# A change to a kernel

A Trainium2 kernel in raw Bass. Each change is traced through the code before it is run; then its result is given, and at the end why.

## The inputs

From the reference program:

~~~python
D_MODEL = 1024
BATCH = 1
SEQ = 1024
DEPTH = 2
CTX_LEN = 256
GRID_W = 64
NORM_EPS = 1e-6
N_MOD = 6
MIX_WIDTH = D_MODEL
SC_WIDTH = MIX_WIDTH // 2
SC_CONV = 3
SC_PAD_LEFT = 1
GLA_HEADS = 4
GLA_VALUE = MIX_WIDTH // 2
GLA_DV = GLA_VALUE // GLA_HEADS
GLA_DK = GLA_DV // 2
GLA_KEY = GLA_HEADS * GLA_DK
GLA_RANK = 16
GLA_TAU = 16.0
GLA_CHUNK = 64
EVEN_SIZES = (SC_WIDTH, SC_WIDTH, SC_WIDTH, GLA_KEY, GLA_VALUE)
EVEN_KV_SIZES = (GLA_KEY, GLA_VALUE, GLA_RANK, GLA_RANK)
EVEN_KV_START = 3 * SC_WIDTH + GLA_KEY + GLA_VALUE
EVEN_IN = EVEN_KV_START + GLA_KEY + GLA_VALUE + 2 * GLA_RANK
EVEN_OUT = SC_WIDTH + GLA_VALUE
LRU_WIDTH = MIX_WIDTH // 2
LRU_HEADS = 4
LRU_HEAD_DIM = LRU_WIDTH // LRU_HEADS
LRU_CONV = 4
LRU_PAD_LEFT = 2
LRU_C = 8.0
SG_WIDTH = MIX_WIDTH // 2
SG_GROUPS = 4
SG_GROUP_DIM = SG_WIDTH // SG_GROUPS
SG_CHUNK = 128
ODD_SIZES = (LRU_WIDTH, LRU_WIDTH, SG_WIDTH, SG_WIDTH)
ODD_IN = 2 * LRU_WIDTH + 2 * SG_WIDTH
N_EXPERTS = 16
~~~

The reference program's inputs, by name, type and shape:

~~~text
x: float32 [1, 1024, 1024]
c: float32 [1, 1024]
ctx: float32 [1, 256, 1024]
c_ctx: float32 [1024]
ada_w: float32 [2, 1024, 6144]
ada_b: float32 [2, 6144]
norm_mix_g: float32 [2, 1024]
norm_ffn_g: float32 [2, 1024]
norm_final_g: float32 [1024]
ev_w_in: float32 [1, 1024, 3104]
ev_conv_w: float32 [1, 3, 512]
ev_conv_b: float32 [1, 512]
ev_decay_up: float32 [1, 2, 16, 256]
ev_decay_b: float32 [1, 2, 256]
ev_norm_g: float32 [1, 512]
ev_w_out: float32 [1, 1024, 1024]
od_w_in: float32 [1, 1024, 2048]
od_conv_w: float32 [1, 4, 512]
od_conv_b: float32 [1, 512]
od_gate_a_w: float32 [1, 2, 4, 128, 128]
od_gate_a_b: float32 [1, 2, 512]
od_gate_x_w: float32 [1, 2, 4, 128, 128]
od_gate_x_b: float32 [1, 2, 512]
od_lambda: float32 [1, 2, 512]
od_sg_norm_g: float32 [1, 512]
od_sg_w: float32 [1, 4, 128, 128]
od_sg_b: float32 [1, 4, 128]
od_w_out: float32 [1, 1024, 1024]
moe_router: float32 [2, 1024, 16]
moe_w_gate: float32 [2, 16, 1024, 1024]
moe_w_up: float32 [2, 16, 1024, 1024]
moe_w_down: float32 [2, 16, 1024, 1024]
~~~

## The kernel

This version passes the check below. Parts that the changes do not touch are left out, as marked.

~~~python
from contextlib import ExitStack
import concourse.bass as bass
from concourse import mybir
F32 = mybir.dt.float32
F32R = mybir.dt.float32r
U32 = mybir.dt.uint32
ALU = mybir.AluOpType
ACT = mybir.ActivationFunctionType
AXX = mybir.AxisListType.X
P = 128
D = 1024
KC = D // P
TL = 8
TC = 2
NT = TL + TC
T = NT * P
LAT = TL * P
CTX = TC * P
BANK = 512
# ... lines 20 to 28 left out
NE = 16
# ... lines 30 to 33 left out
PIECE = 1024
E_BG, E_CG, E_XA, E_Q, E_G, E_K, E_V, E_LR = 0, 512, 1024, 1536, 1792, 2304, 2560, 3072
O_XB, O_GB, O_U, O_V = 0, 512, 1024, 1536
VEC = {}
# ... lines 38 to 41 left out
    VEC[_name] = _row
    _row += _n
NVEC = _row
def build(nc, I, out):
    ctx = ExitStack()
    with ctx:
# ... lines 48 to 57 left out
        vcol = sb("vcol", P)
# ... lines 59 to 71 left out
        gbS = bc[:, :].rearrange("p (c t) -> p c t", c=4)
# ... lines 73 to 75 left out
        router = sb("router", KC * NE)
# ... lines 77 to 80 left out
        vmv = sb("vmv", 2 * TL)
        vsd = sb("vsd", 2 * TL)
# ... lines 83 to 86 left out
        R_H, R_Hr = sb_twice("R_H", KC * T)
        R_C, R_Cr = sb_twice("R_C", KC * T)
        R_M, R_Mr = sb_twice("R_M", 15360)
        R_W, R_Wr = sb_twice("R_W", 11264)
        def tokens_of(region, k, c0, cn):
            if c0 < LAT:
                return region[:, LAT * k + c0:LAT * k + c0 + cn]
            return region[:, KC * LAT + CTX * k + c0 - LAT:KC * LAT + CTX * k + c0 - LAT + cn]
# ... lines 95 to 103 left out
        whigh = [R_Wr[:, a:a + PIECE] for a in high_at]
        wlow = [R_Wr[:, a:a + PIECE] for a in raw_at]
# ... lines 106 to 109 left out
        cat = R_C[:, :].rearrange("p (k t) -> p k t", k=KC)
# ... lines 111 to 115 left out
        TMP = [R_W[:, 6144 + T * i:6144 + T * (i + 1)] for i in range(4)]
        wout = R_W[:, 0:8192].rearrange("p (k n) -> p k n", k=KC)
        XB = [R_W[:, 8192 + D * i:8192 + D * (i + 1)] for i in range(2)]
        XN = R_W[:, 10240:11264]
        whi_out = R_Hr[:, 0:8192].rearrange("p (k n) -> p k n", k=KC)
        wlo_out = R_Wr[:, 0:8192].rearrange("p (k n) -> p k n", k=KC)
        cathi = [R_Mr[:, 12288 + D * i:12288 + D * (i + 1)].rearrange("p (k t) -> p k t", k=KC) for i in range(2)]
        hN = [R_H[:, 8192 + D * i:8192 + D * (i + 1)].rearrange("p (k t) -> p k t", k=KC) for i in range(2)]
        diag = [[R_H[:, 8192 + D * i:8192 + D * (i + 1)] for i in range(2)], [R_M[:, D * i:D * (i + 1)] for i in range(2)]]
        ktok = R_H[:, 0:2560].rearrange("p (t r d) -> p t r d", t=NT, r=2)
        SIN = R_H[:, 2560:7680].rearrange("p (r c e) -> p r c e", r=2, c=NCH)
        attS = R_H[:, 7680:9728].rearrange("p (b r n) -> p b r n", b=2, r=2)
        TST = R_H[:, 9728:10240].rearrange("p (r b e) -> p r b e", r=2, b=2)
        SQ = [R_W[:, 8192 + 512 * i:8192 + 512 * (i + 1)] for i in range(2)]
        RS = [R_W[:, 9216 + 512 * i:9216 + 512 * (i + 1)] for i in range(2)]
        XC = R_M[:, 0:5120].rearrange("p (c t) -> p c t", c=4)
        HL = R_M[:, 5120:9216].rearrange("p (c t) -> p c t", c=4)
# ... lines 133 to 140 stand in the diff
        affT = R_M[:, 14336:14336 + LAT // 2]
        raw = [R_M[:, UNIT * s:UNIT * (s + 1)] for s in range(7)] + [R_H[:, 0:UNIT]]
        wlo = [R_Hr[:, UNIT * s:UNIT * (s + 1)] for s in range(1, 5)]
# ... lines 144 to 163 left out
        ps = ctx.enter_context(nc.psum_tensor("ps", [P, 8, BANK], F32))
        def wide(s, n):
            return ps[:, 3 * s:3 * s + 3, :].rearrange("p b n -> p (b n)")[:, 0:n]
# ... lines 167 to 181 left out
        even_units = [("lr", E_LR + 2 * RANK - P, 0), ("k0", E_K, 1), ("k1", E_K + P, 2), ("v3", E_V + 3 * P, 3),
                      ("v0", E_V, 0), ("v1", E_V + P, 1), ("v2", E_V + 2 * P, 2)]
        even_late = [(n, h + i, c + (h + i) * P) for h in (0, 2) for n, c in (("cg", E_CG), ("xa", E_XA), ("bg", E_BG)) for i in range(2)]
# ... lines 185 to 193 stand in the diff
        slot_of = [s for _, _, s in units]
        n_in_slot = [slot_of[:i + 1].count(slot_of[i]) + (len(range(slot_of[i], N_LATE, WS)) if i >= n_even else 0)
                     for i in range(len(units))]
        previous = [max([j for j in range(i) if slot_of[j] == slot_of[i]], default=None) for i in range(len(units))]
# ... lines 198 to 201 left out
        def gap_ada(i, part):
            group, place = i // 6, 2 * (i % 6) + part
            if place < KC:
# ... lines 205 to 219 stand in the diff
        for j in jobs:
            for e in emptied:
                emptied[e].append(emptied[e][-1] + (j[3] == e))
        job_at = {j[:2] + (i >= n_even_jobs,): i for i, j in enumerate(jobs)}
# ... lines 224 to 231 left out
        weight_low_done = sem("weight_low_done")
        h_high_done = sem("h_high_done")
        h_low_done = sem("h_low_done")
# ... lines 235 to 252 left out
        vector_own = sem("vector_own")
# ... lines 254 to 260 left out
        h_written_by_vector = sem("h_written_by_vector")
        h_written_by_scalar = sem("h_written_by_scalar")
        job_done = sem("job_done")
        job_emptied_by_scalar = sem("job_emptied_by_scalar")
# ... lines 265 to 286 left out
        mixed_high_done = sem("mixed_high_done")
        mixed_low_done = sem("mixed_low_done")
# ... lines 289 to 294 left out
        recurrent_part_done = sem("recurrent_part_done")
        spatial_gate_applied = sem("spatial_gate_applied")
        lru_item_done = sem("lru_item_done")
# ... lines 298 to 330 left out
        odd_weights_loaded = sem("odd_weights_loaded")
# ... lines 332 to 335 left out
        v_normed = sem("v_normed")
        v_statistics_done = sem("v_statistics_done")
        v_deviation_done = sem("v_deviation_done")
        spatial_mixed = sem("spatial_mixed")
# ... lines 340 to 348 left out
        logits_done = sem("logits_done")
# ... lines 350 to 357 left out
        class Chain:
            def __init__(self, eng, s):
                self.eng, self.s, self.n = eng, s, 0
            def mark(self, ins):
                self.n += 1
                ins.then_inc(self.s, 1)
                return self.n
            def do(self, ins):
                self.eng.wait_ge(self.s, self.mark(ins))
# ... lines 367 to 388 left out
        for i, (name, _, _) in enumerate(units):
            if name in ("v0", "v1", "v2", "v3"):
                used_when.append((v_tile_done, NT if name in ("v0", "v1") else 2 * NT))
            elif name in ("w0", "w1", "w2", "w3"):
                used_when.append((v_tile_done, 2 * NT + (TL if name in ("w0", "w1") else 2 * TL)))
            else:
                kind = ("lr", 0) if name == "lr" else (name[:-1], int(name[-1]))
                used_when.append((job_done, job_at[kind + (i >= n_even,)] + 1))
        SPLIT = [(0, BANK), (BANK, BANK), (2 * BANK, T - 2 * BANK)]
# ... lines 398 to 442 left out
        def act_late_ada(act):
            act.wait_ge(projected, NT)
            for a in LATE:
# ... lines 446 to 450 left out
                nc.scalar.copy(late_cols[a - 4], ps[:, 7 - 2 * (a - 4), :]).then_inc(late_columns_copied, 1)
# ... lines 452 to 460 left out
        def banks_free(pe, j):
            if j >= 2:
                if emptied["act"][j - 1]:
# ... lines 464 to 470 stand in the diff
            wh = whigh[slot_of[u]].rearrange("p (k n) -> p k n", k=KC)
            wl = wlow[slot_of[u]].rearrange("p (k n) -> p k n", k=KC)
            for part, (c0, cn) in enumerate(SPLIT):
                if c0 >= n:
# ... lines 475 to 482 stand in the diff
                if part < 2 and beside is not None:
                    what, at = gap_ada(beside, part)
                    if what == "unit":
                        if at == N_FIRST:
                            pe.wait_ge(v_tile_copied, 2 * NT)
                        ada(pe, at)
# ... lines 489 to 494 stand in the diff
            for k in range(KC):
                xh, xl = tokens_of(R_Hr, k, t * P, P), tokens_of(R_Cr, k, t * P, P)
# ... lines 497 to 510 left out
            ada_rows(pe, 0)
# ... lines 512 to 519 stand in the diff
                banks_free(pe, j)
                for c0, cn in SPLIT:
                    ins = pe.matmul(wide(j % 2, T)[:, c0:c0 + cn], decup[96:128, pd * P:(pd + 1) * P],
                                    lrT[96:128, c0:c0 + cn], start=True, stop=True)
                ins.then_inc(job_done, 1)
# ... lines 525 to 527 left out
            for x in range(2 * NT):
                half, t = divmod(x, NT)
                if t == 0:
                    pe.wait_ge(weight_low_done, max(index["v0"], index["v1"]) + 1 if half == 0 else index["v2"] + 1)
# ... lines 532 to 539 left out
        def pe_gla(pe):
            pe.wait_ge(constants_made, N_CONST)
            for p in range(2):
                pe.wait_ge(keys_decayed, p + 1)
                for g in range(5):
                    n = 5 * p + g
                    if p == 0 and g == 0:
                        pe.wait_ge(job_emptied_by_scalar, emptied["act"][n_even_jobs])
                        pe.wait_ge(job_emptied_by_vector, emptied["dve"][n_even_jobs])
# ... lines 549 to 630 left out
        def pe_wout(pe, l):
            nt = NT if l == 0 else TL
            n0 = norm0["ffn0"] if l == 0 else norm0["ffn1"]
            r0 = 0 if l == 0 else NT
            if l == 1:
                pe.wait_ge(job_emptied_by_scalar, emptied["act"][len(jobs)])
# ... lines 637 to 639 left out
            pe.wait_ge(wout_loaded[1], 16 * (l + 1))
            if l == 0:
# ... lines 642 to 648 stand in the diff
                        pe.wait_ge(residual_added, r0 + i - 1)
                    pe.wait_ge(mixed_high_done, r0 + i + 1)
                    pe.wait_ge(mixed_low_done, r0 + i + 1)
# ... lines 652 to 664 left out
                if 2 <= i <= nt + 1:
# ... lines 666 to 669 left out
                        pe.wait_ge(lowrank_weights_loaded, 32 + 16 * (l + 1))
                    else:
                        pe.wait_ge(logit_exps_done, r0 + t)
                    for k in range(KC):
                        ins = pe.matmul(ps[:, 2, 0:NE], hN[t % 2][:, k, :], router[:, k * NE:(k + 1) * NE],
                                        start=(k == 0), stop=(k == KC - 1))
                    ins.then_inc(logits_done, 1)
                if i >= 3:
                    t = i - 3
# ... lines 679 to 688 left out
        def act_root(act, n):
            b = n % 2
            act.wait_ge(squares_summed, n + 1)
            nc.scalar.activation(st[:, 4 * b + 1:4 * b + 2], st[:, 4 * b:4 * b + 1], ACT.Sqrt,
                                 bias=epsc[:, 0:1], scale=1.0 / D).then_inc(root_taken, 1)
# ... lines 694 to 698 left out
        def act_blocks(act, n, l, t, bank):
            act.wait_ge(normed_transposed, n + 1)
            if t >= 2:
                act.wait_ge(logits_done, NT * l + t - 1)
            for k in range(KC // 2, KC):
                sc_, sh_ = columns(l, 1, k, t)
                ins = nc.scalar.activation(hN[t % 2][:, k, :], ps[:, bank + k // 4, (k % 4) * P:(k % 4 + 1) * P],
                                           ACT.Identity, bias=sh_, scale=sc_)
            ins.then_inc(h_written_by_scalar, 1)
        def dve_blocks(dve, n, l, t, bank):
            dve.wait_ge(normed_transposed, n + 1)
            if t >= 2:
                dve.wait_ge(logits_done, NT * l + t - 1)
            for k in range(KC // 2):
                sc_, sh_ = columns(l, 1, k, t)
                ins = nc.vector.tensor_scalar(hN[t % 2][:, k, :],
                                              ps[:, bank + k // 4, (k % 4) * P:(k % 4 + 1) * P], sc_, sh_,
                                              ALU.mult, ALU.add)
            ins.then_inc(h_written_by_vector, 1)
        def act_normed_out(act, n, t, bank):
            act.wait_ge(normed_transposed, n + 1)
            nc.scalar.copy(tile_of(R_C, 4, t), ps[:, bank + 1, :].rearrange("p (k t) -> p k t", k=4)).then_inc(
                h_written_by_scalar, 1)
        def dve_normed_out(dve, n, t, bank):
            dve.wait_ge(normed_transposed, n + 1)
            nc.vector.tensor_copy(tile_of(R_C, 0, t), ps[:, bank, :].rearrange("p (k t) -> p k t", k=4)).then_inc(
                h_written_by_vector, 1)
        MODULATED = [(c0, cn, k) for c0, cn in SPLIT for k in range(KC)]
# ... lines 727 to 747 left out
        def dve_h_rest(dve, full, c0, cn, k):
            dve.wait_ge(vector_own, full)
            nc.vector.tensor_tensor(tokens_of(R_Cr, k, c0, cn), tokens_of(R_C, k, c0, cn), tokens_of(R_Hr, k, c0, cn),
                                    ALU.subtract).then_inc(h_low_done, 1)
        def act_weight_high(act, u):
            act.wait_ge(unit_loaded[slot_of[u]], 16 * n_in_slot[u])
            nc.scalar.copy(whigh[slot_of[u]], wraw[slot_of[u]]).then_inc(weight_high_done, 1)
        def dve_weight_low(dve, u):
            dve.wait_ge(weight_high_done, u + 1)
            nc.vector.tensor_tensor(wlow[slot_of[u]], wraw[slot_of[u]], whigh[slot_of[u]],
                                    ALU.subtract).then_inc(weight_low_done, 1)
# ... lines 759 to 774 left out
        def dve_ada_columns(dve, a):
# ... lines 776 to 784 left out
            for w in range(2):
                src = columns_.rearrange("p (j q r) -> p r q j", j=4, q=4)[:, w]
# ... lines 787 to 790 left out
            if g in (0, 2):
                w_, blk, v0 = (0, 8, VEC["mix_g"]) if g == 0 else (1, 32, VEC["ffn_g"])
# ... lines 793 to 800 left out
        def act_even_job(act, own, j):
            kind, b, n, who = jobs[j]
# ... lines 803 to 841 left out
        def dve_even_job(dve, own, j):
            kind, b, n, who = jobs[j]
# ... lines 844 to 854 left out
            w0 = VEC["ev_conv_w"] + b
# ... lines 856 to 995 left out
        def dve_gates(dve, own, l, ne):
            if l == 1:
                dve.wait_ge(job_done, len(jobs))
# ... lines 999 to 1012 left out
            for c in range(4):
# ... lines 1014 to 1016 left out
                nc.vector.tensor_tensor(wlo_out[:, 2 * c:2 * c + 2, :], wout[:, 2 * c:2 * c + 2, :],
                                        whi_out[:, 2 * c:2 * c + 2, :], ALU.subtract).then_inc(wout_low_done, 1)
        def act_weights_high(act, l, c):
            act.wait_ge(wout_loaded[c // 3], 16 * (l + 1))
            if c == 0:
                if l == 0:
                    act.wait_ge(outputs_done, 10)
                else:
# ... lines 1025 to 1047 stand in the diff
                if m < 2:
                    act_weights_high(act, l, m)
                if l == 1:
                    act.wait_ge(recurrent_part_done, 1)
# ... lines 1052 to 1054 left out
        def dve_wout(dve, own, l):
            nt, n0, r0 = (NT, norm0["ffn0"], 0) if l == 0 else (TL, norm0["ffn1"], NT)
            ne = 64 + NE if l == 0 else 32 + NE
            dve_gates(dve, own, l, ne)
            for i in range(nt + 3):
                if i + 1 < nt:
                    dve_tile_low(dve, l, i + 1)
                if i < nt:
# ... lines 1063 to 1068 left out
                    nc.vector.tensor_tensor(XB[n % 2], XB[n % 2], y, ALU.add).then_inc(residual_added, 1)
                if 1 <= i <= nt:
                    dve_blocks(dve, n0 + i - 1, l, i - 1, 0)
                if 2 <= i <= nt + 1:
                    t, b = i - 2, 16 + 4 * (i % 2)
                    dve.wait_ge(logits_done, r0 + t + 1)
# ... lines 1075 to 1084 left out
                if i >= 3:
                    t = i - 3
                    dve.wait_ge(affinities_transposed, r0 + t + 1)
                    part, col = 32 * (t // (TL // 2)), (t % (TL // 2)) * P
# ... lines 1089 to 1117 left out
        def act_wout(act, own, l):
            nt, n0, r0 = (NT, norm0["ffn0"], 0) if l == 0 else (TL, norm0["ffn1"], NT)
# ... lines 1120 to 1144 left out
        def sp_wout(sp, l):
            nt, n0, r0 = (NT, norm0["ffn0"], 0) if l == 0 else (TL, norm0["ffn1"], NT)
            w = (I["ev_w_out"] if l == 0 else I["od_w_out"]).rearrange("l (k p) n -> (l p) k n", p=P)
            if l == 0:
                sp.wait_ge(job_done, n_even_jobs)
# ... lines 1150 to 1153 left out
            else:
                sp.wait_ge(job_done, len(jobs))
                sp.wait_ge(v_tile_done, 2 * NT + 2 * TL)
                sp.dma_start(wout[:, 0:6, :], w[:, 0:6, :]).then_inc(wout_loaded[0], 16)
                sp.wait_ge(lru_item_done, 8)
# ... lines 1159 to 1165 stand in the diff
                    if i >= 2:
                        sp.wait_ge(tile_stored[n % 2], 16 * xst_count[n - 2])
# ... lines 1168 to 1171 left out
                if i >= 1:
                    t, n = i - 1, n0 + i - 1
                    sp.wait_ge(residual_added, r0 + t + 1)
# ... lines 1175 to 1182 stand in the diff
        def act_square(act, n):
            if not before_mixer(n):
# ... lines 1185 to 1220 left out
        def load_first_unit(sp, l, u):
            w = (I["moe_w_gate"], I["moe_w_up"])[u // 4].rearrange("l e (j k p) n -> (l e j) p k n", j=4, p=P)
            sp.dma_start(raw[u].rearrange("p (k n) -> p k n", k=2), w[4 * NE * l + u % 4]).then_inc(raw_slot_loaded[u], 16)
        def sp_moe(sp, l):
# ... lines 1225 to 1227 left out
            def load(m, e, e2, odd):
                u, slot = first_unit(l, m, e, odd)
                for j in range(4):
# ... lines 1231 to 1240 left out
                    src = w[m][(n0 + e) * 4 + j] if isinstance(e, int) else \
# ... lines 1242 to 1250 left out
        def pe_moe(pe, l):
            n0 = NE * l
            C = CAPC if l == 0 else 0
            def unit(m, e, e2, odd, j, lo, hi, bank):
# ... lines 1255 to 1257 left out
                wh, wl = (x[j].rearrange("p (k n) -> p k n", k=2) for x in (whi, wlo))
# ... lines 1259 to 1354 left out
        def act_moe(act, l):
            n0 = NE * l
            C = CAPC if l == 0 else 0
# ... lines 1358 to 1445 left out
        def dve_moe(dve, l):
            n0 = NE * l
            C = CAPC if l == 0 else 0
# ... lines 1449 to 1489 left out
            def step(e2, odd):
# ... lines 1491 to 1532 left out
                if C:
                    src = ps[:, 7, 0:8 * C].rearrange("p (k h t) -> p h k t", k=4, h=2)
# ... lines 1535 to 1569 left out
        def pool_moe(pool, l):
            n0 = NE * l
            C = CAPC if l == 0 else 0
# ... lines 1573 to 1591 left out
            def scatter(count, first):
# ... lines 1593 to 1605 left out
                if C:
# ... lines 1607 to 1609 left out
                    pool.indirect_dma_start(out=xres, out_offset=bass.IndirectOffsetOnAxis(ap=gidx[0:C, 3:4], axis=0),
                                            in_=outc[0:C, :], in_offset=None, compute_op=ALU.add).then_inc(context_rows_scattered, 16)
# ... lines 1612 to 1637 left out
        def act_final(act):
            n0 = norm0["final"]
            act.wait_ge(rows_scattered, 16 * 2 * NE)
            for t in range(TL):
                q = 32 + 4 * t
                act.wait_ge(tile_in_loaded[t], 16 * 3)
                nc.scalar.activation(XN, FB[t], ACT.Square, accum_out=st[:, q:q + 1]).then_inc(squares_summed, 1)
                act.wait_ge(squares_summed, n0 + t + 1)
# ... lines 1646 to 1652 stand in the diff
                own.do(nc.vector.reciprocal(st[:, q + 2:q + 3], st[:, q + 1:q + 2]))
                nc.vector.scalar_tensor_tensor(out=FB[t], in0=FB[t], scalar=st[:, q + 2:q + 3], in1=bc[:, 3 * D:4 * D],
                                               op0=ALU.mult, op1=ALU.mult).then_inc(final_tile_done, 1)
        def pe_odd(pe):
# ... lines 1657 to 1659 left out
            pe.wait_ge(odd_weights_loaded, 64)
# ... lines 1661 to 1667 left out
            for kind, b in odd_order:
                if kind in ("ga", "gx"):
# ... lines 1670 to 1678 left out
                    ins.then_inc(job_done, 1)
                    j += 1
                elif kind == "v":
                    half, t = divmod(b, TL)
                    if t == 0:
                        pe.wait_ge(weight_low_done, index["w1" if half == 0 else "w3"] + 1)
# ... lines 1685 to 1707 stand in the diff
                    tile_in(act, n)
                    act_square(act, n)
                    act_root(act, n)
# ... lines 1711 to 1724 stand in the diff
                    nc.scalar.activation(vln[:, t, 256 * half:256 * half + 256], ps[:, 6 + b % 2, 0:256],
                                         ACT.Gelu_apprx_tanh).then_inc(v_gelu_done, 1)
# ... lines 1727 to 1734 left out
                act.wait_ge(job_done, j + 1)
                w = wide(j % 2, jobs[j][2])
                if kind == "xb":
                    nc.scalar.copy(TMP[b], w).then_inc(job_emptied_by_scalar, 1)
                elif kind in ("gb", "u"):
                    nc.scalar.activation(uS[b] if kind == "u" else gbS[:, b, :], w, ACT.Gelu_apprx_tanh).then_inc(job_emptied_by_scalar, 1)
                else:
                    c, d = b // 2, b % 2
                    x = 1 if kind == "gx" else 0
                    v0 = VEC["gate_x_b" if x else "gate_a_b"] + 4 * d + c
                    if b >= 1:
                        act.wait_ge(lru_item_done, b)
                    else:
                        act.wait_ge(odd_conv_done, 4)
                    nc.scalar.activation(TMP[x], w, ACT.Sigmoid, bias=vcol[:, v0:v0 + 1]).then_inc(job_emptied_by_scalar, 1)
                    if x:
                        m = 4 * d + c
                        act.wait_ge(job_emptied_by_scalar, emptied["act"][j + 1])
# ... lines 1753 to 1755 left out
                        act.wait_ge(lru_square_done, b + 1)
# ... lines 1757 to 1775 stand in the diff
                    for i, (a, z) in groups.items():
                        if b == TL + z - 1:
                            for t in range(a, z):
                                dve.wait_ge(v_gelu_done, TL + t + 1)
                                ins = nc.vector.bn_stats(vst[:, 6 * t:6 * t + 6], vln[:, t, :])
                            own.do(ins)
                            for t in range(a, z):
# ... lines 1783 to 1795 stand in the diff
                    tap = [vcol[:, w0 + 4 * i:w0 + 4 * i + 1] for i in range(4)]
                    own.do(nc.vector.tensor_scalar(XC[:, b, :], TMP[b], tap[2],
                                                   vcol[:, VEC["od_conv_b"] + b:VEC["od_conv_b"] + b + 1],
# ... lines 1799 to 1810 left out
                elif kind == "gx":
                    c, d = b // 2, b % 2
                    dve.wait_ge(job_emptied_by_scalar, emptied["act"][j + 1])
# ... lines 1814 to 1822 left out
                    if d == 0:
                        own.do(nc.vector.tensor_tensor_scan(h[:, LAT:T], TMP[0][:, LAT:T], TMP[1][:, LAT:T], 0.0,
                                                            ALU.mult, ALU.add))
                        nc.vector.tensor_tensor_scan(HL[:, c, :], TMP[0][:, 0:LAT], TMP[1][:, 0:LAT], h[:, T - 1:T],
                                                     ALU.mult, ALU.add).then_inc(lru_item_done, 1)
                    else:
                        rev = slice(None, None, -1)
                        own.do(nc.vector.tensor_tensor_scan(h[:, LAT:T][:, rev], TMP[0][:, LAT:T][:, rev],
                                                            TMP[1][:, LAT:T][:, rev], 0.0, ALU.mult, ALU.add))
                        own.do(nc.vector.tensor_tensor_scan(h[:, 0:LAT][:, rev], TMP[0][:, 0:LAT][:, rev],
# ... lines 1833 to 1861 stand in the diff
            own.do(pool.memset(ident[:, :], 0.0))
            pool.affine_select(out=ident[:, :], in_=ident[:, :], compare_op=ALU.not_equal, fill=1.0, base=0,
# ... lines 1864 to 1887 left out
        def _(sp):
# ... lines 1889 to 1898 left out
            for name, src, rows in small:
                sp.dma_start(vrow[VEC[name]:VEC[name] + rows, :],
                             flat(src).rearrange("(r n) -> r n", n=P)).then_inc(small_vectors_loaded, 16)
            sp.dma_start(adab_row[0:96, :], flat(I["ada_b"]).rearrange("(r n) -> r n", n=P)).then_inc(small_vectors_loaded, 16)
# ... lines 1903 to 1909 left out
            for d in range(2):
                sp.dma_start(decup[96 + RANK * d:96 + RANK * (d + 1), 256 * d:256 * (d + 1)], I["ev_decay_up"][0, d]).then_inc(lowrank_weights_loaded, 16)
# ... lines 1912 to 1930 left out
            for name in ("xb0", "xb1", "xb2"):
                load_unit(index[name])
            sp.wait_ge(rows_scattered, 16 * NE)
            sp.wait_ge(context_rows_scattered, 16 * NE)
# ... lines 1935 to 1941 stand in the diff
                load_unit(u)
# ... lines 1943 to 1956 left out
        def _(act):
# ... lines 1958 to 1962 left out
            for w, name in enumerate(("c", "c_ctx")):
                nc.scalar.activation(s3[:, :, w], vcol[:, VEC[name]:VEC[name] + KC], ACT.Silu).then_inc(cond_silu_done, 1)
# ... lines 1965 to 2077 left out
~~~

## The check

Each version is built for the chip and then run in the instruction-level simulator with its race detector on. The run must end, and the outputs must be finite and agree with the reference within bounds. A version can fail by a data race, a semaphore race, a deadlock, NaN or inf, wrong values, a read of memory that it has not written, or a refusal by the build. The simulator fills memory that was never written with NaN and refuses most reads of bytes that still belong to an earlier tile.

## Change 1, to the kernel above

~~~diff
--- before.py
+++ after.py
@@ -133,8 +133,8 @@
         vln = R_M[:, 9216:13312].rearrange("p (t n) -> p t n", t=TL)
         sgw = R_M[:, 13312:13824].rearrange("p (g n) -> p g n", g=4)
         sgwT = R_M[:, 13824:14336].rearrange("p (g n) -> p g n", g=4)
-        sgb = R_M[:, 14848:15360].rearrange("p (g n) -> p g n", g=4)
-        cat1 = R_C[:, 0:8192].rearrange("p (k t) -> p k t", k=KC)
+        sgain = R_M[:, 14848:15360]
+        sgb = R_M[:, 14336:14848].rearrange("p (g n) -> p g n", g=4)
         catlo = [R_Cr[:, :].rearrange("p (k t) -> p k t", k=KC), R_Cr[:, 0:8192].rearrange("p (k t) -> p k t", k=KC)]
         gatew = [R_M[:, a:a + 512].rearrange("p (x d j) -> p x d j", x=2, d=2) for a in (14336, 13312)]
         uS = [R_H[:, 8192:9216], R_H[:, 9216:10240], R_C[:, 8192:9216], R_C[:, 9216:10240]]
@@ -185,9 +185,9 @@
         even_late += [("g", i, E_G + i * P) for i in range(4)] + [("q", i, E_Q + i * P) for i in range(2)]
         even_units += [(f"{n}{b}", col, i % 3) for i, (n, b, col) in enumerate(even_late)]
         odd_units = [("xb0", O_XB, 0), ("xb1", O_XB + P, 1), ("xb2", O_XB + 2 * P, 2), ("xb3", O_XB + 3 * P, 0),
-                     ("w0", O_V, 1), ("w1", O_V + P, 2), ("gb0", O_GB, 0), ("w2", O_V + 2 * P, 1), ("w3", O_V + 3 * P, 2),
-                     ("gb1", O_GB + P, 0), ("gb2", O_GB + 2 * P, 1), ("gb3", O_GB + 3 * P, 2),
-                     ("u0", O_U, 0), ("u1", O_U + P, 1), ("u2", O_U + 2 * P, 2), ("u3", O_U + 3 * P, 0)]
+                     ("w0", O_V, 1), ("w1", O_V + P, 2), ("gb0", O_GB, 0), ("gb1", O_GB + P, 0), ("gb2", O_GB + 2 * P, 0),
+                     ("gb3", O_GB + 3 * P, 0), ("w2", O_V + 2 * P, 1), ("w3", O_V + 3 * P, 2),
+                     ("u0", O_U, 0), ("u1", O_U + P, 0), ("u2", O_U + 2 * P, 1), ("u3", O_U + 3 * P, 2)]
         n_even = len(even_units)
         units = even_units + odd_units
         index = {name: i for i, (name, _, _) in enumerate(units)}
@@ -205,15 +205,15 @@
                 return "unit", N_FIRST + KC * group + place
             return ("rows", 1 + group) if place == 9 else (None, None)
         odd_order = [("xb", c) for c in range(4)]
-        fill = [[("v", i) for i in range(6)], [("v", 6), ("v", 7), ("gb", 0)],
-                [("v", i) for i in range(8, 14)], [("v", 14), ("v", 15), ("gb", 1)],
-                [("gb", 2)], [("gb", 3), ("u", 0)], [("u", 1)], [("u", 2), ("u", 3)]]
+        fill = [[("gb", 0)] + [("v", i) for i in (0, 1, 2)], [("gb", 1)] + [("v", i) for i in (3, 4, 5)],
+                [("gb", 2)] + [("v", i) for i in (6, 7)], [("gb", 3)] + [("v", i) for i in (8, 9, 10)],
+                [("u", 0)] + [("v", i) for i in (11, 12, 13)], [("u", 1)] + [("v", i) for i in (14, 15)],
+                [("u", 2)] + [("mix", t) for t in range(TL)], [("u", 3)]]
         for it in range(8):
             odd_order += [("ga", it), ("gx", it)] + fill[it]
-        split_behind = {("xb", 0): ["xb3"], ("xb", 1): ["w0"], ("xb", 2): ["w1"], ("xb", 3): ["gb0"], ("v", 7): ["w2", "w3"],
-                        ("gb", 0): ["gb1"], ("v", 15): ["gb2", "gb3"], ("gb", 1): ["u0"], ("gb", 2): ["u1"],
-                        ("gb", 3): ["u2"], ("u", 0): ["u3"]}
-        odd_jobs = [(k, i, T if k in ("xb", "ga", "gx") else LAT, "act") for k, i in odd_order if k != "v"]
+        split_behind = {("xb", 1): ["xb3", "w0"], ("xb", 2): ["w1"], ("xb", 3): ["gb0"], ("v", 2): ["gb1"], ("v", 5): ["gb2"],
+                        ("v", 7): ["gb3"], ("ga", 3): ["w2", "w3"], ("v", 10): ["u0"], ("v", 13): ["u1"], ("ga", 6): ["u2", "u3"]}
+        odd_jobs = [(k, i, T if k in ("xb", "ga", "gx") else LAT, "act") for k, i in odd_order if k not in ("v", "mix")]
         jobs = even_jobs + odd_jobs
         n_even_jobs = len(even_jobs)
         emptied = {"act": [0], "dve": [0]}
@@ -464,7 +464,7 @@
                     pe.wait_ge(job_emptied_by_scalar, emptied["act"][j - 1])
                 if emptied["dve"][j - 1]:
                     pe.wait_ge(job_emptied_by_vector, emptied["dve"][j - 1])
-        def job(pe, j, u, h_from=None, beside=None):
+        def job(pe, j, u, beside=None):
             n = jobs[j][2]
             banks_free(pe, j)
             pe.wait_ge(weight_low_done, u + 1)
@@ -475,8 +475,6 @@
                     break
                 o = wide(j % 2, n)[:, c0:c0 + cn]
                 for k in range(KC):
-                    if h_from is not None:
-                        pe.wait_ge(h_low_done, h_from + KC * part + k + 1)
                     pe.matmul(o, wh[:, k, :], tokens_of(R_Hr, k, c0, cn), start=(k == 0), stop=False)
                     pe.matmul(o, wh[:, k, :], tokens_of(R_Cr, k, c0, cn), start=False, stop=False)
                     ins = pe.matmul(o, wl[:, k, :], tokens_of(R_Hr, k, c0, cn), start=False, stop=(k == KC - 1))
@@ -489,6 +487,22 @@
                     elif what == "rows":
                         ada_rows(pe, at)
             ins.then_inc(job_done, 1)
+        def job_pair(pe, j, u, h_from):
+            banks_free(pe, j)
+            banks_free(pe, j + 1)
+            pe.wait_ge(weight_low_done, u + 2)
+            for part, (c0, cn) in enumerate(SPLIT):
+                for k in range(KC):
+                    pe.wait_ge(h_low_done, h_from + KC * part + k + 1)
+                    for x in range(2):
+                        o = wide((j + x) % 2, T)[:, c0:c0 + cn]
+                        wh = whigh[slot_of[u + x]].rearrange("p (k n) -> p k n", k=KC)
+                        wl = wlow[slot_of[u + x]].rearrange("p (k n) -> p k n", k=KC)
+                        pe.matmul(o, wh[:, k, :], tokens_of(R_Hr, k, c0, cn), start=(k == 0), stop=False)
+                        pe.matmul(o, wl[:, k, :], tokens_of(R_Hr, k, c0, cn), start=False, stop=False)
+                        ins = pe.matmul(o, wh[:, k, :], tokens_of(R_Cr, k, c0, cn), start=False, stop=(k == KC - 1))
+                        if part == len(SPLIT) - 1 and k == KC - 1:
+                            ins.then_inc(job_done, 1)
         def v_tile(pe, x, t, s):
             vh, vl = pair_of(high_at, s), pair_of(raw_at, s)
             o = ps[:, 6 + x % 2, 0:256].rearrange("p (u n) -> p u n", u=2)
@@ -512,8 +526,8 @@
         def pe_even(pe):
             pe.wait_ge(h_written_by_vector, NT)
             pe.wait_ge(h_written_by_scalar, NT)
-            for j in range(3):
-                job(pe, j, j, h_from=0 if j == 0 else None)
+            job_pair(pe, 0, 0, 0)
+            job(pe, 2, 2)
             j = 3
             pe.wait_ge(lowrank_weights_loaded, 32)
             for pd in range(4):
@@ -642,7 +656,7 @@
                 pe.wait_ge(outputs_scaled, 10)
             else:
                 pe.wait_ge(recurrent_part_done, 1)
-                pe.wait_ge(spatial_gate_applied, TL)
+                pe.wait_ge(spatial_gate_applied, TL + 4)
             for i in range(nt + 3):
                 if i < nt:
                     if i >= 2:
@@ -1025,23 +1039,30 @@
                     act.wait_ge(job_done, len(jobs))
                     act.wait_ge(v_tile_done, 2 * NT + 2 * TL)
             nc.scalar.copy(whi_out[:, 2 * c:2 * c + 2, :], wout[:, 2 * c:2 * c + 2, :]).then_inc(wout_high_done, 1)
+        def mixed_tile(l, i):
+            if l == 0:
+                return [(0, KC, cat[:, :, i * P:(i + 1) * P])]
+            return [(0, 4, HL[:, :, i * P:(i + 1) * P])] + \
+                   [(k, k + 2, region[:, KC * LAT:KC * T].rearrange("p (g t) -> p g t", g=2)[:, :, i * P:(i + 1) * P])
+                    for k, region in ((4, R_H), (6, R_C))]
         def act_tile_high(act, l, i):
-            src = (cat, cat1)[l]
             if i == 0:
                 if l == 0:
                     act.wait_ge(outputs_scaled, 10)
                     act.wait_ge(features_reloaded, 32)
                 else:
                     act.wait_ge(recurrent_part_done, 1)
-                    act.wait_ge(spatial_gate_applied, TL)
+                    act.wait_ge(spatial_gate_applied, TL + 4)
             if i >= 2:
                 act.wait_ge(projected, NT * l + i - 1)
-            nc.scalar.copy(cathi[i % 2], src[:, :, i * P:(i + 1) * P]).then_inc(mixed_high_done, 1)
+            for k0, k1, src in mixed_tile(l, i):
+                ins = nc.scalar.copy(cathi[i % 2][:, k0:k1, :], src)
+            ins.then_inc(mixed_high_done, 1)
         def dve_tile_low(dve, l, i):
-            src = (cat, cat1)[l]
             dve.wait_ge(mixed_high_done, NT * l + i + 1)
-            nc.vector.tensor_tensor(catlo[l][:, :, i * P:(i + 1) * P], src[:, :, i * P:(i + 1) * P], cathi[i % 2],
-                                    ALU.subtract).then_inc(mixed_low_done, 1)
+            for k0, k1, src in mixed_tile(l, i):
+                ins = nc.vector.tensor_tensor(catlo[l][:, k0:k1, i * P:(i + 1) * P], src, cathi[i % 2][:, k0:k1, :], ALU.subtract)
+            ins.then_inc(mixed_low_done, 1)
         def act_gates(act, l):
             for m, (row, _, _) in enumerate(gate_rows(l)):
                 n = (0 if l == 0 else 4) + m
@@ -1159,7 +1180,7 @@
                 sp.dma_start(wout[:, 6:8, :], w[:, 6:8, :]).then_inc(wout_loaded[1], 16)
             sl, sc_ = (x_rows, c_rows) if l == 0 else (xres, xres)
             if l == 1:
-                sp.wait_ge(spatial_gate_applied, TL)
+                sp.wait_ge(spatial_gate_applied, TL + 4)
             for i in range(nt + 1):
                 if i < nt:
                     n = n0 + i
@@ -1175,8 +1196,14 @@
                     sp.dma_start(xres[t * P:(t + 1) * P, :], XB[n % 2]).then_inc(tile_stored[n % 2], 16)
                     sp.wait_ge(tile_normed, n + 1)
                     sp.dma_start(xnd[t * P:(t + 1) * P, :], XN).then_inc(normed_stored, 16)
-                if 1 <= i <= 6:
+                if l == 0 and 1 <= i <= 6:
                     load_first_unit(sp, l, i - 1)
+                if l == 1 and 1 <= i <= 3:
+                    load_first_unit(sp, l, (0, 1, 5)[i - 1])
+                if l == 1 and i == 7:
+                    sp.wait_ge(mixed_low_done, NT + TL)
+                    for u in (2, 3, 4):
+                        load_first_unit(sp, l, u)
                 if i == 0:
                     sp.dma_start(router[:, :].rearrange("p (k e) -> p k e", e=NE),
                                  I["moe_router"][l].rearrange("(k p) e -> p k e", p=P)).then_inc(lowrank_weights_loaded, 16)
@@ -1646,7 +1673,7 @@
                 nc.scalar.activation(st[:, q + 1:q + 2], st[:, q:q + 1], ACT.Sqrt, bias=epsc[:, 0:1],
                                      scale=1.0 / D).then_inc(root_taken, 1)
         def dve_final(dve, own):
-            dve.wait_ge(odd_weights_loaded, 80)
+            dve.wait_ge(odd_weights_loaded, 96)
             for t in range(TL):
                 q = 32 + 4 * t
                 dve.wait_ge(root_taken, norm0["final"] + t + 1)
@@ -1685,23 +1712,28 @@
                     if b >= 2:
                         pe.wait_ge(v_gelu_done, b - 1)
                     v_tile(pe, b, t, 1)
-                else:
-                    job(pe, j, index[f"{kind}{b}"], h_from=len(MODULATED) if (kind, b) == ("xb", 0) else None)
+                elif kind == "mix":
+                    pe.wait_ge(v_normed, TL)
+                    if b >= 2:
+                        pe.wait_ge(spatial_gate_applied, b - 1)
+                    for g in range(4):
+                        ins = pe.matmul(ps[:, 6 + b % 2, g * P:(g + 1) * P], vln[:, b, g * P:(g + 1) * P], sgwT[:, g, :],
+                                        start=True, stop=True)
+                    ins.then_inc(spatial_mixed, 1)
+                elif (kind, b) == ("xb", 0):
+                    job_pair(pe, j, index["xb0"], len(MODULATED))
+                    j += 2
+                elif (kind, b) != ("xb", 1):
+                    job(pe, j, index[f"{kind}{b}"])
                     j += 1
-            pe.wait_ge(v_normed, TL)
-            for t in range(TL):
-                if t >= 2:
-                    pe.wait_ge(spatial_gate_applied, t - 1)
-                for g in range(4):
-                    ins = pe.matmul(ps[:, 6 + t % 2, g * P:(g + 1) * P], vln[:, t, g * P:(g + 1) * P], sgwT[:, g, :],
-                                    start=True, stop=True)
-                ins.then_inc(spatial_mixed, 1)
         groups = {0: (0, 3), 1: (3, 6), 2: (6, 8)}
         def act_gate_weights(act, c):
             for x, name in enumerate(("od_gate_a_w", "od_gate_x_w")):
                 act.dma_start(gatew[c % 2][:, x], I[name][0, :, c].rearrange("d i j -> i d j")).then_inc(gate_weights_loaded[c % 2], 16)
         def act_odd(act, own):
             n0 = norm0["mix1"]
+            for name in ("xb0", "xb1", "xb2"):
+                act_weight_high(act, index[name])
             for t in range(NT + 1):
                 if t < NT:
                     n = n0 + t
@@ -1711,14 +1743,14 @@
                 if t >= 1:
                     act_normed_out(act, n0 + t - 1, t - 1, 2 * ((t - 1) % 2))
             act_h_high(act, 1, n0)
-            for name in ("xb0", "xb1", "xb2"):
-                act_weight_high(act, index[name])
             act.wait_ge(spatial_weights_transposed, 1)
             nc.scalar.copy(sgwT.rearrange("p g n -> p (g n)"), ps[:, 7, :]).then_inc(spatial_weights_copied, 1)
             act.wait_ge(spatial_weights_copied, 1)
             act_gate_weights(act, 1)
             j = n_even_jobs
             for kind, b in odd_order:
+                if kind == "mix":
+                    continue
                 if kind == "v":
                     half, t = divmod(b, TL)
                     act.wait_ge(v_tile_done, 2 * NT + b + 1)
@@ -1757,19 +1789,21 @@
                         nc.scalar.activation(TMP[2], TMP[2], ACT.Sqrt).then_inc(lru_root_done, 1)
                         if d == 1 and c < 2:
                             act_gate_weights(act, c + 2)
+                        if d == 1 and c == 2:
+                            act.dma_start(sgb, I["od_sg_b"].rearrange("l g i -> (l g) i").partition_broadcast(P)).then_inc(odd_weights_loaded, 16)
                 for name in split_behind.get((kind, b), ()):
                     act_weight_high(act, index[name])
                 j += 1
         def dve_odd(dve, own):
             n0 = norm0["mix1"]
+            for name in ("xb0", "xb1", "xb2"):
+                dve_weight_low(dve, index[name])
             for t in range(NT + 1):
                 if t < NT:
                     dve_norm(dve, own, n0 + t)
                 if t >= 1:
                     dve_normed_out(dve, n0 + t - 1, t - 1, 2 * ((t - 1) % 2))
             dve_h_low(dve, own, 1)
-            for name in ("xb0", "xb1", "xb2"):
-                dve_weight_low(dve, index[name])
             j = n_even_jobs
             for kind, b in odd_order:
                 if kind == "v":
@@ -1783,13 +1817,31 @@
                                 ins = nc.vector.bn_aggr(vmv[:, 2 * t:2 * t + 2], vst[:, 6 * t:6 * t + 6])
                             ins.then_inc(v_statistics_done, 1)
                             dve.wait_ge(v_deviation_done, i + 1)
-                            own.do(nc.vector.reciprocal(vsd[:, 8 + a:8 + z], vsd[:, a:z]))
+                            dve.wait_ge(odd_weights_loaded, 64)
+                            nc.vector.reciprocal(vsd[:, 8 + a:8 + z], vsd[:, a:z])
                             for t in range(a, z):
-                                nc.vector.tensor_scalar(vln[:, t, :], vln[:, t, :], vmv[:, 2 * t:2 * t + 1],
-                                                        vsd[:, 8 + t:9 + t], ALU.subtract, ALU.mult).then_inc(v_normed, 1)
+                                ins = nc.vector.scalar_tensor_tensor(out=vln[:, t, :], in0=vln[:, t, :], scalar=vmv[:, 2 * t:2 * t + 1],
+                                                                     in1=sgain, op0=ALU.subtract, op1=ALU.mult)
+                            own.do(ins)
+                            for t in range(a, z):
+                                nc.vector.tensor_scalar(vln[:, t, :], vln[:, t, :], vsd[:, 8 + t:9 + t], None,
+                                                        ALU.mult).then_inc(v_normed, 1)
                     for name in split_behind.get((kind, b), ()):
                         dve_weight_low(dve, index[name])
                     continue
+                if kind == "mix":
+                    dve.wait_ge(spatial_mixed, b + 1)
+                    dve.wait_ge(odd_weights_loaded, 80)
+                    own.mark(nc.vector.tensor_tensor(vln[:, b, :].rearrange("p (g n) -> p g n", g=4),
+                                                     ps[:, 6 + b % 2, :].rearrange("p (g n) -> p g n", g=4), sgb, ALU.add))
+                    dve.wait_ge(vector_own, own.n)
+                    dve.sem_inc(spatial_gate_applied, 1)
+                    if b == TL - 1:
+                        for g in range(3):
+                            dve_gate_applied(dve, g)
+                    continue
+                if (kind, b) == ("u", 3):
+                    dve_gate_applied(dve, 3)
                 if kind == "xb":
                     dve.wait_ge(job_emptied_by_scalar, emptied["act"][j + 1])
                     w0 = VEC["od_conv_w"] + b
@@ -1833,29 +1885,18 @@
                                                             TMP[1][:, 0:LAT][:, rev], h[:, LAT:LAT + 1],
                                                             ALU.mult, ALU.add))
                         nc.vector.tensor_tensor(HL[:, c, :], HL[:, c, :], h[:, 0:LAT], ALU.add).then_inc(lru_item_done, 1)
+                        dve.wait_ge(lru_item_done, b + 1)
+                        dve.wait_ge(job_emptied_by_scalar, emptied["act"][job_at[("gb", c, True)] + 1])
+                        ins = nc.vector.tensor_tensor(HL[:, c, :], HL[:, c, :], gbS[:, c, :], ALU.mult)
+                        if c == 3:
+                            ins.then_inc(recurrent_part_done, 1)
                 for name in split_behind.get((kind, b), ()):
                     dve_weight_low(dve, index[name])
                 j += 1
-            dve.wait_ge(lru_item_done, 8)
-            dve.wait_ge(job_emptied_by_scalar, emptied["act"][len(jobs)])
-            dve.wait_ge(job_done, len(jobs))
-            for c in range(4):
-                ins = nc.vector.tensor_tensor(cat1[:, c, :], gbS[:, c, :], HL[:, c, :], ALU.mult)
-            ins.then_inc(recurrent_part_done, 1)
-            for t in range(TL):
-                dve.wait_ge(spatial_mixed, t + 1)
-                for g in range(4):
-                    o = ps[:, 6 + t % 2, g * P:(g + 1) * P]
-                    v0 = VEC["sg_norm_g"] + g
-                    ins = nc.vector.scalar_tensor_tensor(out=o, in0=o, scalar=vcol[:, v0:v0 + 1], in1=sgb[:, g, :],
-                                                         op0=ALU.mult, op1=ALU.add)
-                own.do(ins)
-                for pair, region in enumerate((R_H, R_C)):
-                    u2 = region[:, KC * LAT:KC * T].rearrange("p (g t) -> p g t", g=2)[:, :, t * P:(t + 1) * P]
-                    ins = nc.vector.tensor_tensor(cat1[:, 4 + 2 * pair:6 + 2 * pair, t * P:(t + 1) * P], u2,
-                                                  ps[:, 6 + t % 2, 256 * pair:256 * (pair + 1)].rearrange("p (g t) -> p g t", g=2),
-                                                  ALU.mult)
-                ins.then_inc(spatial_gate_applied, 1)
+        def dve_gate_applied(dve, g):
+            dve.wait_ge(job_emptied_by_scalar, emptied["act"][job_at[("u", g, True)] + 1])
+            u3 = uS[g].rearrange("p (t n) -> p t n", t=TL)
+            nc.vector.tensor_tensor(u3, u3, vln[:, :, g * P:(g + 1) * P], ALU.mult).then_inc(spatial_gate_applied, 1)
         @block.gpsimd
         def _(pool):
             own = Chain(pool, pool_own)
@@ -1935,7 +1976,7 @@
             for t in range(NT):
                 sp.dma_start(xin[t], tok_tile(xres, xres[LAT:T, :], t)).then_inc(tile_in_loaded[t], 16)
             sp.dma_start(sgw, I["od_sg_w"].rearrange("l g i j -> i (l g) j")).then_inc(odd_weights_loaded, 16)
-            sp.dma_start(sgb, I["od_sg_b"].rearrange("l g i -> (l g) i").partition_broadcast(P)).then_inc(odd_weights_loaded, 16)
+            sp.dma_start(sgain, I["od_sg_norm_g"][0].partition_broadcast(P)).then_inc(odd_weights_loaded, 16)
             for x, name in enumerate(("od_gate_a_w", "od_gate_x_w")):
                 sp.dma_start(gatew[0][:, x], I[name][0, :, 0].rearrange("d i j -> i d j")).then_inc(odd_weights_loaded, 16)
             for u in range(index["xb3"], len(units)):
~~~

### Trace

1. Hunks in order.
- Views: `cat1` goes, `sgain` takes R_M 14848:15360, and `sgb` moves to R_M 14336:14848.
- `odd_units`, `fill`, `split_behind` and `odd_jobs` are reordered, with a new kind "mix".
- `job` loses `h_from`. `job_pair` is new on banks 0 to 5 and is used for jobs 0 and 1 and for xb0 and xb1.
- The waits on `spatial_gate_applied` grow from TL to TL + 4.
- `mixed_tile` gives the sources for `cathi` and `catlo`.
- In layer 1, `load_first_unit` is reordered.
- The final wait on `odd_weights_loaded` goes from 80 to 96.
- PE mixes inside the loop (banks 6 and 7).
- Weight splits xb0 to xb2 move before the norm.
- `sgb` is loaded from the ACT queue after gx 5.
- DVE applies the gain before mixing, adds the bias into `vln`, multiplies into `uS` in place, and multiplies `gbS` into `HL` in place.

2. Unit order against split order. The splits run xb3, w0 (xb 1), w1 (xb 2), gb0 (xb 3), gb1 (v 2), gb2 (v 5), gb3 (v 7), w2, w3 (ga 3), u0 (v 10), u1 (v 13), u2, u3 (ga 6). That equals the list order, so `weight_high_done, u + 1` counts correctly. Does a split overwrite a slot in use? gb1 (slot 0) is split after v 2, which PE runs after gb 0. w2 and w3 (slots 1, 2) follow v 7. u1 (slot 0) follows v 13, which follows u 0. u2 and u3 follow v 15. Each closes.

3. Can PE need a unit before its split? v 8 stands in `fill[3]` and waits for w3, split at ga 3, earlier in the same round. u 2 stands behind gx 6, split at ga 6. u 0 stands after gx 4, split at v 10 in `fill[3]`. No cycle.

4. `job_pair` calls `banks_free` for j and j + 1. For each part it runs 8 k values on two accumulation groups, in banks 0-2 and 3-5. The `start` of one group is never in the other's bank, so no bits are cleared across groups. On the last part and k = 7 it increments `job_done` twice, once per x. In `pe_odd`, `j += 2` for xb 0 and xb 1 is skipped, so the numbering holds.

5. `odd_weights_loaded`: sgw, sgain and two gate weights make 64. `sgb` makes 80 and the final gain 96. Could part of the final gain meet the mix wait at 80? `dve_final` reads it at `bc[:, 3 * D:4 * D]`, which is where `gbS` lives. The issue line is left out. On the printed lines nothing shows an early issue; the old wait of 80 plus one new 16 gives 96.

6. `sgb` at 14336:14848 is `gatew[0]`. The last user of `gatew[0]` is c = 2, jobs ga 5 and gx 5. ACT issues the DMA at gx with d == 1 and c == 2, after `act.wait_ge(job_done, j + 1)`, so PE's reads are complete. c = 3 uses `gatew[1]` at 13312. This closes.

7. Gain algebra. The mix output has channels on partitions and tokens on the free axis. Formerly the gain was per partition after mixing. Now `sgain` lies along the channels of `vln` before mixing. Mixing runs over tokens, so the gain commutes. Does the rstd multiply see its operands? `own.do(ins)` waits on the last gain instruction, which stands after the reciprocal on the in-order DVE queue. This closes.

8. Mix loop: b = 0 writes bank 6 after `v_normed` reaches 8, so all gelu reads of banks 6 and 7 are over. b = 2 waits for 1 and b = 7 for 6. DVE adds `sgb`, waits its own mark, then `sem_inc`, giving 8 after b = 7. Four `dve_gate_applied` calls make 12 = TL + 4. `vln[:, b]` is overwritten only after `spatial_mixed, b + 1`, after PE read it. This closes.

9. `HL` is multiplied after `dve.wait_ge(lru_item_done, b + 1)` and after the gb c job is emptied. gb 3 is in `fill[3]`, before gx 7. Layer 1 loads raw 2, 3 and 4, which include `HL`, only at i == 7 after `mixed_low_done, NT + TL`. `HL` is kept alive correctly.

10. How long must `uS` now live? Formerly the product went to `cat1` (R_C 0:8192). Now `u3` is written in place: uS[0] is R_H 8192:9216 and uS[1] is R_H 9216:10240. `mixed_tile(1, i)` reads `R_H[:, KC * LAT:KC * T]`, with KC * LAT = 8192 and KC * T = 10240, at columns i*128 for every i from 0 to 7. So these bytes must survive until tile 7 has been converted.

11. Who else writes R_H 8192:10240 during `wout`? `hN = [R_H[:, 8192 + D * i:8192 + D * (i + 1)]...]` with D = 1024, so hN[0] is exactly uS[0] and hN[1] is uS[1]. `dve_blocks` writes `hN[t % 2][:, k, :]` for k 0 to 3 and `act_blocks` for k 4 to 7, in both layers. `diag[1]` lies in R_M, so it is not involved.

12. DVE trips in layer 1. At i = 1 it runs `dve_tile_low(2)`, then `dve_blocks` for t = 0, which writes R_H 8192:8704, that is, uS[0] tokens 0 to 511. At i = 2 `dve_tile_low(3)` reads uS[0] tokens 384 to 511, R_H 8576:8704. The same queue has just overwritten them with the normalised tile 0. This is certain from the printed lines.

13. Is ACT's read of the same bytes ordered? `act_tile_high(3)` waits `projected, NT + 2`, tile 1's projection. PE reaches that without waiting for hN of tile 0, whose logits come at PE iteration 2. `dve_blocks` for t = 0 waits `normed_transposed` and, earlier on the queue, `mixed_high_done, NT + 3`, so it is ordered after tile 2's high copy only. No printed wait places the tile 3 copy before or after that write. The body of `act_wout` is left out; a wait there on `logits_done` ahead of the copy could order it behind the write, but would leave the values wrong.

14. The Trainium skill's overview says engines run in parallel and meet only through semaphores, and that unsynchronised concurrent access is a real hazard. The DVE write of R_H 8192:8704 and ACT's read of 8576:8704 are such a pair on the printed waits. Later tiles are hit too: ACT's own t = 0 blocks write 8704:9216, tokens 512 to 1023, before tiles 4 to 7 are copied.

15. Could `catlo` collide? `catlo[1]` writes R_Cr 0:8192 and the sources in R_C begin at 8192. `dve_gates` waits `job_done, len(jobs)` first. No overlap. The early xb0 to xb2 splits depend on `high_at` and `xin`, which are left out.

16. Forecast. The overlap of `hN` with the live `uS` is certain and breaks layer 1's mixer output on any schedule. During the run the detector should first meet the unordered pair, the ACT copy of tile 3 against `dve_blocks` of tile 0. Wrong values are the fallback if left-out waits order that pair.

Verdict before the run: it fails with a data race (chance of passing: 4 in 100).

### Result

The version failed with a data race.

~~~text
RaceCondition: Single-core race (core 0)
READ(R_H) without proper synchronization with prior op WRITE(R_H) which is DVE instruction #1418, but this READ is only synchronized with DVE instructions through #1414.
Prior Instruction I-14271 : DVE TensorScalarPtr out=[dt.float32@R_H_set+8576:[[10240, 128], [1, 128]]] in=[dt.float32@ps_set+384:[[4096, 128], [1, 128]], dt.float32@scg_set+54:[[64, 128], [1, 1]], dt.float32@modc_set+150:[[192, 128], [1, 1]]] op0=AluOpType.mult reverse0=False op1=AluOpType.add reverse1=False apply_transpose=False is_tensor_scalar_addr=False is_scalar_tensor_tensor=False is_tensor_tensor_scan=False negate_second_output=False  update:S[h_written_by_vector]++1
Current Instruction I-11504 : ACT TensorCopy out=[dt.float32r@R_M_r_set+13824:[[15360, 128], [1, 256]]] in=[dt.float32@R_H_set+8576:[[10240, 128], [1024, 2], [1, 128]]] 
~~~

## Trying a fix

Steps 10 to 14 found this. DVE #1418 is `dve_blocks` t = 0, k = 3: R_H 8192 + 384 = 8576. ACT I-11504 copies tile 3, k = 4 and 5, into `cathi[1]` at 13824, synchronised only through #1414. Layer 1 needs other `hN` bytes; R_M 4096:5120 and 9216:10240 lie idle until raw 2 and 4 load.

~~~diff
--- before.py
+++ after.py
@@ -122,4 +122,5 @@
         cathi = [R_Mr[:, 12288 + D * i:12288 + D * (i + 1)].rearrange("p (k t) -> p k t", k=KC) for i in range(2)]
         hN = [R_H[:, 8192 + D * i:8192 + D * (i + 1)].rearrange("p (k t) -> p k t", k=KC) for i in range(2)]
+        hN1 = [R_M[:, a:a + D].rearrange("p (k t) -> p k t", k=KC) for a in (4096, 9216)]
         diag = [[R_H[:, 8192 + D * i:8192 + D * (i + 1)] for i in range(2)], [R_M[:, D * i:D * (i + 1)] for i in range(2)]]
         ktok = R_H[:, 0:2560].rearrange("p (t r d) -> p t r d", t=NT, r=2)
@@ -686,5 +687,5 @@
                         pe.wait_ge(logit_exps_done, r0 + t)
                     for k in range(KC):
-                        ins = pe.matmul(ps[:, 2, 0:NE], hN[t % 2][:, k, :], router[:, k * NE:(k + 1) * NE],
+                        ins = pe.matmul(ps[:, 2, 0:NE], (hN, hN1)[l][t % 2][:, k, :], router[:, k * NE:(k + 1) * NE],
                                         start=(k == 0), stop=(k == KC - 1))
                     ins.then_inc(logits_done, 1)
@@ -717,5 +718,5 @@
             for k in range(KC // 2, KC):
                 sc_, sh_ = columns(l, 1, k, t)
-                ins = nc.scalar.activation(hN[t % 2][:, k, :], ps[:, bank + k // 4, (k % 4) * P:(k % 4 + 1) * P],
+                ins = nc.scalar.activation((hN, hN1)[l][t % 2][:, k, :], ps[:, bank + k // 4, (k % 4) * P:(k % 4 + 1) * P],
                                            ACT.Identity, bias=sh_, scale=sc_)
             ins.then_inc(h_written_by_scalar, 1)
@@ -726,5 +727,5 @@
             for k in range(KC // 2):
                 sc_, sh_ = columns(l, 1, k, t)
-                ins = nc.vector.tensor_scalar(hN[t % 2][:, k, :],
+                ins = nc.vector.tensor_scalar((hN, hN1)[l][t % 2][:, k, :],
                                               ps[:, bank + k // 4, (k % 4) * P:(k % 4 + 1) * P], sc_, sh_,
                                               ALU.mult, ALU.add)
@@ -1201,6 +1202,7 @@
                 if l == 1 and 1 <= i <= 3:
                     load_first_unit(sp, l, (0, 1, 5)[i - 1])
-                if l == 1 and i == 7:
+                if l == 1 and i == nt:
                     sp.wait_ge(mixed_low_done, NT + TL)
+                    sp.wait_ge(logits_done, NT + TL)
                     for u in (2, 3, 4):
                         load_first_unit(sp, l, u)
~~~

Layer 1's `hN` now avoids `uS`, `HL`, `cathi` and the early raw slots 0, 1 and 5. Raw 2, 3 and 4 load only after the last tile's logits, whose inputs the SP queue has already supplied, so no cycle shows. The old contents, `XC` and `vln`, are finished before `wout` starts. The risks are left-out uses of `hN` or of the two gaps, a `UNIT` other than the likely 2048, and a later fault of the change that this race hid. Chance of passing: 77 in 100.

The patched version passed the check.

The pass confirms that layer 1 no longer writes its normalised blocks over the live `uS`, and that neither the likely 2048 columns of `UNIT` nor left-out lines, at which the try guessed, upset it; the patched version was not run on a chip. It cures the fault. It gives up the early start of raw units 2, 3 and 4; unit 3 shares no bytes with `hN1` if `UNIT` is 2048, so its delay is likely more order than needed.

## Why change 1 failed

The rule comes from the message: a read must be ordered with the earlier write. Before the change, the product went to `cat1` in R_C and the converters waited for `spatial_gate_applied`, so `uS` was dead when `hN` was written.

The code settles harm on a chip (not run): DVE's queue writes 8192:8704 before `dve_tile_low` of tile 3 reads 8576:8704, so the data is lost even with a wait added.

The trace in hindsight. The forecast was right. Steps 10 to 13 decided it, and they hold. The result settles step 13's doubt: nothing in the left-out body of `act_wout` ordered the copy behind the write. Step 14's claim on ACT's own blocks and tiles 4 to 7 rests on that left-out body. Steps 5 and 15 left `bc` loading and the early splits open; the patched version leaves them unchanged and passes in the simulator. The trace named no separate second fault.

To carry over. When a change computes a result in place instead of copying it to another buffer, list every view that aliases the buffer which now holds the result, and check that none is written between the write of the result and its last read, on the same queue as well as on others.
